# A change to a kernel

A Trainium2 kernel in raw Bass. Each change is traced through the code before it is run; then its result is given, and at the end why.

## The inputs

From the reference program:

~~~python
D_MODEL = 1024
BATCH = 1
SEQ = 256
DEPTH = 2
DEC_BATCH = 8
DEC_SEQ = 1
PAST_LEN = 1024
PAGE_SIZE = 128
N_POOL_LAYERS = (DEPTH + 1) // 2
N_NSA_LAYERS = DEPTH // 2
POOL_WINDOWS = (2, 4, 8, 16)
N_POOL_GROUPS = len(POOL_WINDOWS)
POOL_GROUP = D_MODEL // N_POOL_GROUPS
POOL_BUF = max(POOL_WINDOWS) - 1
N_HEADS = 16
HEAD_DIM = D_MODEL // N_HEADS
N_KV_HEADS = 4
GQA = N_HEADS // N_KV_HEADS
CMP_BLOCK = 32
SLC_BLOCK = 64
SLC_TOPK = 16
WINDOW = 512
Q_BLOCK = 64
N_BRANCH = 3
KV_W = N_KV_HEADS * HEAD_DIM
Q_W = N_HEADS * HEAD_DIM
NSA_IN_COLS = Q_W + 6 * KV_W + N_BRANCH * N_HEADS
FORCE_BONUS = 1000.0
D_FF = 3584
N_EXPERTS = 8
TOP_K = 2
EPS = 1e-6
NEG = -1e30
kernel_name = 'pool_nsa_hybrid_decode_step'
_drawn_inputs = setup_inputs
def setup_inputs(seed: int = 0) -> dict:
    key = jax.random.key(seed)
    k = jax.random.split(key, 24)
    f32 = jnp.float32
    n_pages = PAST_LEN // PAGE_SIZE
    n_used = DEC_BATCH * n_pages
    n_phys = n_used + n_used // 4
    win_buf = min(WINDOW, PAST_LEN)
    def nrm(kk, shape, s):
        return jax.random.normal(kk, shape, f32) * s
    page_table = jax.random.permutation(k[5], n_phys)[:n_used].astype(jnp.int32).reshape(DEC_BATCH, n_pages)
    return {
        'x_prompt': nrm(k[0], (BATCH, SEQ, D_MODEL), 1.0),
        'x_sample': nrm(k[1], (DEC_BATCH, DEC_SEQ, D_MODEL), 1.0),
        'state_pool': nrm(k[2], (N_POOL_LAYERS, DEC_BATCH, POOL_BUF, D_MODEL), 1.0),
        'cache_kv': nrm(k[3], (N_NSA_LAYERS, n_phys, PAGE_SIZE, 4, N_KV_HEADS, HEAD_DIM), 1.0),
        'state_win': nrm(k[4], (N_NSA_LAYERS, DEC_BATCH, win_buf, 2, N_KV_HEADS, HEAD_DIM), 1.0),
        'page_table': page_table,
        'norm_mix': 1.0 + nrm(k[6], (DEPTH, D_MODEL), 0.05),
        'w_pool': nrm(k[7], (N_POOL_LAYERS, N_POOL_GROUPS, POOL_GROUP, POOL_GROUP), POOL_GROUP ** -0.5),
        'pool_scale': 0.5 + nrm(k[8], (N_POOL_LAYERS, D_MODEL), 0.05),
        'w_nsa_in': nrm(k[9], (N_NSA_LAYERS, D_MODEL, NSA_IN_COLS), D_MODEL ** -0.5),
        'w_cmp_k': (1.0 + nrm(k[10], (N_NSA_LAYERS, CMP_BLOCK, N_KV_HEADS), 0.1)) / CMP_BLOCK,
        'w_cmp_v': (1.0 + nrm(k[11], (N_NSA_LAYERS, CMP_BLOCK, N_KV_HEADS), 0.1)) / CMP_BLOCK,
        'w_nsa_out': nrm(k[12], (N_NSA_LAYERS, Q_W, D_MODEL), Q_W ** -0.5),
        'norm_ffn': 1.0 + nrm(k[13], (DEPTH, D_MODEL), 0.05),
        'w_ffn_gate': nrm(k[14], (N_POOL_LAYERS, D_MODEL, D_FF), D_MODEL ** -0.5),
        'w_ffn_up': nrm(k[15], (N_POOL_LAYERS, D_MODEL, D_FF), D_MODEL ** -0.5),
        'w_ffn_down': nrm(k[16], (N_POOL_LAYERS, D_FF, D_MODEL), D_FF ** -0.5),
        'w_router': nrm(k[17], (N_NSA_LAYERS, D_MODEL, N_EXPERTS), D_MODEL ** -0.5),
        'w_moe_gate': nrm(k[18], (N_NSA_LAYERS, N_EXPERTS, D_MODEL, D_FF), D_MODEL ** -0.5),
        'w_moe_up': nrm(k[19], (N_NSA_LAYERS, N_EXPERTS, D_MODEL, D_FF), D_MODEL ** -0.5),
        'w_moe_down': nrm(k[20], (N_NSA_LAYERS, N_EXPERTS, D_FF, D_MODEL), D_FF ** -0.5),
        'norm_final': 1.0 + nrm(k[21], (D_MODEL,), 0.05),
    }
def setup_inputs(seed=0):
    import zlib
    import numpy as np
    out = dict(_drawn_inputs(seed))
    spreads = {}
    factors = {'w_cmp_k': 8.0, 'w_cmp_v': 6.163}
    for name, (base, spread) in spreads.items():
        noise = np.random.default_rng([zlib.crc32(name.encode()), seed]).standard_normal(out[name].shape)
        drawn = base * np.exp(spread * noise) if base else spread * noise
        out[name] = __import__('jax').numpy.asarray(drawn.astype(out[name].dtype))
    for name, factor in factors.items():
        out[name] = (out[name] * factor).astype(out[name].dtype)
    return out
~~~

## The kernel

This version passes the check below. Parts that the changes do not touch are left out, as marked.

~~~python
from contextlib import ExitStack
import numpy as np
import concourse.bass as bass
from concourse import mybir
F32 = mybir.dt.float32
I32 = mybir.dt.int32
ALU = mybir.AluOpType
ACT = mybir.ActivationFunctionType
AX = mybir.AxisListType.X
P = 128
D = 1024
NC = D // P
TP = 256
TS = 8
T = TP + TS
EPS = 1e-6
NEG = -1e30
POOL_WINDOWS = (2, 4, 8, 16)
POOL_BUF = 15
NH, NKV, GQA, HD = 16, 4, 4, 64
KVW = NKV * HD
QW = NH * HD
PAST = 1024
PAGE = 128
NPAGE = PAST // PAGE
CMP = 32
NCMP_P = TP // CMP
NCMP_D = PAST // CMP
SLC = 64
NSLC_D = PAST // SLC
WIN = 512
FORCE = 1000.0
SCALE = HD ** -0.5
DFF = 3584
NE = 8
FG = 512
NG = DFF // FG
FS = FG // P
NSLOT = 7
TILE = NC * FG
CAP = T // 3
NTC = 3
MAXI = NE + 8
EXPERT_TILES = 3 * NG
USES_BEFORE = 4
SLOPES = np.exp2(-8.0 * np.arange(1, NH + 1, dtype=np.float32) / NH).astype(np.float32)
# ... lines 47 to 85 left out
def const_columns():
    at, cols = 0, {}
    for name, a in constants().items():
        cols[name] = (at, a.shape[1])
        at += a.shape[1]
    return cols, at
class Steps:
    def __init__(self, eng, sem):
        self.eng, self.sem, self.n, self.per, self.it = eng, sem, 0, 0, None
    def __call__(self, ins):
        ins.then_inc(self.sem, 1)
        self.n += 1
    def settle(self):
        if self.it is None:
            self.eng.wait_ge(self.sem, self.n)
        else:
            self.eng.wait_ge(self.sem, self.it * self.per + self.n)
    def loop(self, it, per):
        self.it, self.per, self.start = it, per, self.n
    def end(self):
        assert self.n - self.start == self.per, (self.n - self.start, self.per)
        self.it = None
def bc(ap, axis, n):
    shape = list(ap.shape)
    shape.insert(axis, n)
    return ap.unsqueeze(axis).to_broadcast(shape)
def build(nc, x_prompt, x_sample, state_pool, cache_kv, state_win, page_table, norm_mix, w_pool, pool_scale,
# ... lines 113 to 117 left out
    with ctx:
        def sb(name, shape, dt=F32):
            return ctx.enter_context(nc.sbuf_tensor(name, shape, dt))
        def sem(name):
            return ctx.enter_context(nc.semaphore(name))
        mm = nc.tensor.matmul
        tr = nc.tensor.transpose
# ... lines 125 to 127 left out
        def K(name, rows=P):
            a, n = cols[name]
            return cst[0:rows, a:a + n]
        ident = K("ident")
        ones = K("ones")
        ring = sb("ring", [P, NSLOT, TILE])
        xT = sb("xT", [P, NC, T])
# ... lines 135 to 140 left out
        rms = sb("rms", [P, T])
        rstd = sb("rstd", [P, T])
        pages = sb("pages", [1, TS * NPAGE], I32)
        wn = sb("wn", [P, 2, NKV])
        wcT = sb("wcT", [NKV, 2, CMP])
        wkT = sb("wkT", [P, 2, 2, CMP])
        wb = sb("wb", [P, 2, NKV, 4])
        AR = 15800
        arena = sb("arena", [P, AR])
        banks = ctx.enter_context(nc.psum_tensor("banks", [P, 8, 512], F32))
        def carve(base, *sizes):
            out, at = [], 0
            for n in sizes:
                out.append(base[:, at:at + n])
                at += n
            assert at <= base.shape[1], (at, base.shape)
            return out
        early = ring[:, 5:7, :].rearrange("p s n -> p (s n)")
        x_nat_f, xs_nat, st_nat, wpool_f, stT_f = carve(early, 2 * D, D, D, 2 * D, NC * TS * POOL_BUF)
# ... lines 160 to 164 left out
        sq = sq_f.rearrange("p (c t) -> p c t", c=NC)
# ... lines 166 to 179 left out
        KC_, VC_, KS_, VS_, KW_, VW_ = range(6)
# ... lines 181 to 195 left out
        KT = kt_f.rearrange("p (s t) -> p s t", s=2)
# ... lines 197 to 200 left out
        PR = PR_f.rearrange("p (s r t) -> p s r t", s=4, r=2)
        PT = PT_f.rearrange("p (s t) -> p s t", s=3)
        pst = pst_f.rearrange("p (s n r) -> p s n r", s=4, n=4)
        NEG_MAX, SUM, INV_SUM, WEIGHT = range(4)
# ... lines 205 to 224 left out
        eps = sb("eps", [P, 1])
        consts_in, vecs_in, xin, xsin, states_in, wpool_in, router_in, wgates_in, wcmp_in, pages_in = (
            sem(n) for n in ("consts_in", "vecs_in", "xin", "xsin", "states_in", "wpool_in", "router_in", "wgates_in",
                             "wcmp_in", "pages_in"))
# ... lines 229 to 231 left out
        xt_ps, xt_act, xt_dve, st_ps, st_sb, vec_ps, vec_sb, wkT_ps, wkT_sb, wb_ready = (
            sem(n) for n in ("xt_ps", "xt_act", "xt_dve", "st_ps", "st_sb", "vec_ps", "vec_sb", "wkT_ps", "wkT_sb",
                             "wb_ready"))
        sq_ready, ms_ready, rms_ready, h_ready = (sem(n) for n in ("sq_ready", "ms_ready", "rms_ready", "h_ready"))
        po_ps, po_sb, pooled, mixed, pool_added = (sem(n) for n in ("po_ps", "po_sb", "pooled", "mixed", "pool_added"))
        gu_ps, silu_done, hid_done, down_ps, ffn_added = (sem(n) for n in (
            "gu_ps", "silu_done", "hid_done", "down_ps", "ffn_added"))
# ... lines 239 to 249 left out
        vcn_ps, vcn_sb, pdt_ps, pdt_sb, od_ps, od_sb, wo_ps, wo_added = (sem(n) for n in (
            "vcn_ps", "vcn_sb", "pdt_ps", "pdt_sb", "od_ps", "od_sb", "wo_ps", "wo_added"))
# ... lines 252 to 255 left out
        gt_ps, gt_sb, yn_sb, so_ps, so_added, yt_ps, yt_sb = (sem(n) for n in (
            "gt_ps", "gt_sb", "yn_sb", "so_ps", "so_added", "yt_ps", "yt_sb"))
# ... lines 258 to 263 left out
        N_PROJ = 21
        UNITS = 6 * TS
        def slot_view(s, shape):
            if shape == "up":
                return ring[:, s, :].rearrange("p (c f) -> p c f", c=NC)
            return ring[:, s, :].rearrange("p (q n) -> p q n", q=FS)
        def extra(s):
            return 16 if s in (O_TILE0 % NSLOT, (O_TILE0 + 1) % NSLOT) else 0
        def wait_tile(eng, t):
            eng.wait_ge(tile_in[t % NSLOT], 16 * (t // NSLOT + 1) + (16 if t >= O_TILE0 else 0))
        def wait_expert_tile(eng, i, j):
            s, u = j % NSLOT, j // NSLOT
            eng.wait_ge(tile_in[s], i * (16 * 3) + (16 * (USES_BEFORE + u + 1) + extra(s)))
        def ffn_tile(wg, wu, wd, j):
            g, kind = divmod(j, 3)
            if kind < 2:
                w = (wg, wu)[kind]
                return w.rearrange("(c p) f -> p c f", p=P)[:, :, g * FG:(g + 1) * FG], "up"
            return wd.rearrange("(q p) n -> p q n", p=P)[:, g * FS:(g + 1) * FS, :], "down"
        def kb_value(n):
            return sum(16 * (4 if m < 2 * TS else 9) for m in range(n % 3, n + 1, 3))
        GCOL = QW + 6 * KVW
# ... lines 286 to 288 left out
        def _(sp):
# ... lines 290 to 334 left out
            sp.wait_ge(pages_in, 16)
            def load_pages(b, half, dst, c0, c1, done):
                for n in range(4):
                    at = b * NPAGE + half * 4 + n
                    pid = sp.value_load(pages[0:1, at:at + 1], min_val=0, max_val=cache_kv.shape[1] - 1)
                    src = cache_kv[0, bass.ds(pid, 1)].rearrange("o t s k d -> (o t) (s k d)")
                    sp.dma_start(dst[:, n], src[:, c0:c1]).then_inc(done, 16)
            def expert_tile(i, j, weights):
                s = j % NSLOT
                if j >= NSLOT or not isinstance(i, int):
                    g, kind = divmod(j - NSLOT if j >= NSLOT else j + 2 * NSLOT, 3)
                    back = 0 if j >= NSLOT else NG
                    sp.wait_ge(mgu_ps if kind < 2 else mdn_ps, i * NG + (g + 1 - back))
                src, shape = ffn_tile(*weights, j)
                sp.dma_start(slot_view(s, shape), src).then_inc(tile_in[s], 16)
# ... lines 350 to 381 left out
            def dyn(w, e):
                return w[0, bass.ds(e, 1)].rearrange("o a b -> (o a) b")
# ... lines 384 to 397 left out
        def _(gp):
            for s, w in enumerate((w_cmp_k, w_cmp_v)):
                for q in range(4):
                    gp.dma_start(wn[CMP * q:CMP * (q + 1), s, :], w[0]).then_inc(wcmp_in, 16)
            with nc.allow_non_contiguous_dma(reason="256 numbers"):
                for s, w in enumerate((w_cmp_k, w_cmp_v)):
                    gp.dma_start(wcT[:, s, :], w[0].rearrange("c k -> k c")).then_inc(wcmp_in, 16)
            gp.dma_start(new_pool_sample[0, :, 0:POOL_BUF - 1], state_pool[0, :, 1:POOL_BUF]).then_inc(stored, 16)
            gp.wait_ge(po_sb, 2)
            gp.dma_start(new_pool_prompt[0, 0], pool_out[0:POOL_BUF, :]).then_inc(stored, 16)
            gp.dma_start(new_pool_sample[0, :, POOL_BUF - 1], pool_out[POOL_BUF:POOL_BUF + TS, :]).then_inc(stored, 16)
            gp.wait_ge(mixed, NC)
            gp.wait_ge(stored, 16 * 3)
            gp.memset(qz_f, 0.0).then_inc(qz_zero, 1)
            gp.memset(qa_f, 0.0).then_inc(qz_zero, 1)
            gp.memset(kcz_f, 0.0).then_inc(qz_zero, 1)
            gp.wait_ge(nat_act, 5)
            gp.wait_ge(nat_dve, 4)
            for j in range(2):
                rows = slice(j * P, (j + 1) * P)
                gp.dma_start(new_kv_prompt[0, 0, rows].rearrange("t s k d -> t (s k d)"), kvn[:, j, 0:4 * KVW]
                             ).then_inc(stored, 16)
                gp.dma_start(new_win_prompt[0, 0, rows].rearrange("t s k d -> t (s k d)"), kvn[:, j, 4 * KVW:]
                             ).then_inc(stored, 16)
            gp.dma_start(new_kv_sample[0].rearrange("b q s k d -> (b q) (s k d)"), kvs[0:TS, 0:4 * KVW]
                         ).then_inc(stored, 16)
            gp.dma_start(new_win_sample[0, :, WIN - 1].rearrange("b s k d -> b (s k d)"), kvs[0:TS, 4 * KVW:]
                         ).then_inc(stored, 16)
            gp.wait_ge(yt_sb, 6)
            gp.dma_start(y_prompt[0].rearrange("(j p) d -> p j d", p=P), yout[:, 0:2, :]).then_inc(stored, 16)
            gp.dma_start(y_sample.rearrange("b q d -> (b q) d"), yout[0:TS, 2, :]).then_inc(stored, 16)
        @block.tensor
        def _(pe):
            def norm_sums(k):
                for half in range(2):
                    pe.wait_ge(sq_ready, 2 * k + half + 1)
                    for c in range(4 * half, 4 * half + 4):
                        last = mm(banks[:, 7, 0:T], ones, sq[:, c], start=(c == 0), stop=(c == NC - 1))
                last.then_inc(ms_ready, 1)
            def h_chunk(k, c):
                pe.wait_ge(h_ready, NC * k + c + 1)
            def keep_clock(n, bank):
                for _ in range(n):
                    mm(banks[:, bank, :], ones, cst[:, 0:512], start=True, stop=True)
            pe.wait_ge(consts_in, 16)
            pe.wait_ge(xin, 16)
            pe.wait_ge(xsin, 16)
            for c in range(NC):
                for j in range(2):
                    tr(banks[:, c, j * P:(j + 1) * P], x_nat[:, j, c * P:(c + 1) * P], ident)
                tr(banks[:, c, TP:T], xs_nat[0:TS, c * P:(c + 1) * P], ident[0:TS, 0:TS]).then_inc(xt_ps, 1)
            pe.wait_ge(vecs_in, 6 * 16)
            pe.wait_ge(xt_dve, 3)
            tr(banks[:, 2, 0:48], vec_rows[:, :], ident[0:48, 0:48]).then_inc(vec_ps, 1)
            pe.wait_ge(xt_act, 4)
            norm_sums(0)
            pe.wait_ge(wcmp_in, 10 * 16)
            for a in range(2):
                last = mm(banks[:, 4, 64 * a:64 * (a + 1)], K("k_rows", NKV)[:, P * a:P * (a + 1)],
                          wcT[:, :, :].rearrange("k s c -> k (s c)"), start=True, stop=True)
            last.then_inc(wkT_ps, 1)
            n_state = TS * POOL_BUF
            pe.wait_ge(states_in, 16)
            for c in range(NC):
                last = tr(banks[:, c // 4, (c % 4) * n_state:(c % 4 + 1) * n_state],
                          st_nat[0:n_state, c * P:(c + 1) * P], ident[0:n_state, 0:n_state])
                if c % 4 == 3:
                    last.then_inc(st_ps, 1)
            pe.wait_ge(xt_dve, 4)
            for c in range(NC):
                h_chunk(0, c)
                last = tr(banks[0:POOL_BUF + TS, 5 + c // 4, (c % 4) * P:(c % 4 + 1) * P],
                          hT[:, c, TP - POOL_BUF:T], ident)
                if c % 4 == 3:
                    last.then_inc(po_ps, 1)
            pe.wait_ge(wpool_in, 4 * 16)
            pe.wait_ge(st_sb, 2)
            pe.wait_ge(vec_sb, 1)
            pe.wait_ge(wkT_sb, 1)
            pe.wait_ge(po_sb, 2)
            for g in range(4):
                pe.wait_ge(pooled, g + 1)
                for e in range(2):
                    for c in range(2):
                        last = mm(banks[:, 2 * g + e, 0:T], wpool[:, g, c, e * P:(e + 1) * P], pl[:, 2 * g + c],
                                  start=(c == 0), stop=(c == 1))
                    last.then_inc(mixed, 1)
            norm_sums(1)
            def dense_up(g):
                for s in range(FS):
                    u = FS * g + s
                    if u >= 2:
                        pe.wait_ge(hid_done, u - 1)
                    for kind in range(2):
                        t = 3 * g + kind
                        if s == 0:
                            wait_tile(pe, t)
                        w = slot_view(t % NSLOT, "up")
                        for c in range(NC):
                            if u == 0 and kind == 0:
                                h_chunk(1, c)
                            last = mm(banks[:, 2 * kind + u % 2, 0:T], w[:, c, s * P:(s + 1) * P], hT[:, c],
                                      start=(c == 0), stop=(c == NC - 1))
                    last.then_inc(gu_ps, 1)
            def dense_down(g):
                t = 3 * g + 2
                wait_tile(pe, t)
                pe.wait_ge(hid_done, FS * (g + 1))
                w = slot_view(t % NSLOT, "down")
                for d in range(NC):
                    u = NC * g + d
                    if u >= 4:
                        pe.wait_ge(ffn_added, u - 3)
                    for s in range(FS):
                        last = mm(banks[:, 4 + u % 4, 0:T], w[:, s, d * P:(d + 1) * P], hid[:, g % 2, s],
                                  start=(s == 0), stop=(s == FS - 1))
                    last.then_inc(down_ps, 1)
# ... lines 515 to 577 left out
            last.then_inc(cs_ps, 1)
            mm(banks[:, 2, 0:KVW], K("blk_of", NCMP_P), vcn_p[0:NCMP_P, :], start=True, stop=True).then_inc(rep_ps, 1)
            pe.wait_ge(qz_ready, 1)
            pe.wait_ge(wb_ready, 1)
            for r, kind in enumerate((KS_, KW_)):
                for a in range(2):
# ... lines 584 to 605 left out
            def unit_scores(n):
                b, u = divmod(n, 6)
                a, bank = (u % 2, u // 2) if u < 4 else (u - 4, 2)
                pe.wait_ge(kt_dve if n % 2 else kt_act, n // 2 + 1)
                if n == 4:
                    pe.wait_ge(vcz_ready, 2)
                mm(banks[:, bank, :], qz[:, a, b], KT[:, n % 2], start=(b == 0 and a == 0),
                   stop=(b == TS - 1 and a == 1), skip_group_check=True).then_inc(sc_done, 1)
            def compress_half(m, s):
                b, hf = divmod(m, 2)
# ... lines 616 to 627 left out
            def compressed_scores(b):
                pe.wait_ge(kc_sb, b + 1)
                for a in range(2):
                    last = mm(banks[:, 3, 32:32 + NCMP_D], qz[:, a, b], kcT[:, b % 2, a],
                              start=False, stop=(b == TS - 1 and a == 1), skip_group_check=True)
                last.then_inc(kc_used, 1)
# ... lines 634 to 649 left out
            pe.wait_ge(gates_ready, 1)
            mm(banks[:, 6, 64:112], K("spread_b", TS), gn[0:TS, 2, :], start=True, stop=True).then_inc(gd_ps, 1)
            pe.wait_ge(dec_read, 1)
            for b in range(TS):
# ... lines 654 to 658 left out
            pe.wait_ge(imp_in, 1)
            mm(banks[:, 6, 0:NSLC_D], K("same_kv"), sm16[:, 0:NSLC_D], start=True, stop=True).then_inc(imp_ps, 1)
            def where(n):
                m, r = divmod(n, 4)
                a, g = divmod(m, GQA)
                k2, i = divmod(r, 2)
                return m, a, g, k2, i, slice(HD * k2, HD * (k2 + 1))
            def prompt_scores(n):
                m, a, g, k2, i, half = where(n)
                if n >= 2:
                    pe.wait_ge(ps_in, n - 1)
                for r, kind in enumerate((KS_, KW_)):
                    last = mm(banks[:, 4 + n % 2, 256 * r:256 * r + P * (i + 1)], qT[half, a, g, i * P:(i + 1) * P],
                              zkv[half, 2 * kind + a, 0:P * (i + 1)], start=True, stop=True)
                last.then_inc(ps_ps, 1)
            def prompt_transposes(n):
                i = n % 2
                pe.wait_ge(pw_ready, n + 1)
                if n >= 2:
                    pe.wait_ge(pt_sb, n - 1)
                for r in range(2):
                    for t in range(i + 1):
                        at = (r * (i + 1) + t) * P
                        last = tr(banks[:, 2 + n % 2, at:at + P], PR[:, n % 4, r, t * P:(t + 1) * P], ident)
                last.then_inc(pt_ps, 1)
            def prompt_values(n):
# ... lines 685 to 697 left out
                last.then_inc(pv_done, 1)
            def decode_values(b, quarter):
                n = 2 * TS + b
                if quarter == 0:
# ... lines 702 to 715 left out
            def decode_outputs(b):
                pe.wait_ge(od_nat, b + 1)
                for a in range(2):
                    last = tr(banks[:, 6 + b % 2, KVW + NH * a:KVW + NH * (a + 1)], odn[0:NH, P * a:P * (a + 1)],
                              ident[0:NH, 0:NH])
                last.then_inc(odt_ps, 1)
# ... lines 722 to 752 left out
            for c in range(NC):
                if c >= 4:
                    pe.wait_ge(wo_added, c - 3)
                for m in range(8):
                    a, g = divmod(m, GQA)
# ... lines 758 to 761 left out
            norm_sums(3)
            pe.wait_ge(wo_added, 7)
            keep_clock(5, 6)
            for c in range(NC):
# ... lines 766 to 768 left out
                for c in range(NC):
                    last = mm(banks[0:CAP, 6, NE * j:NE * (j + 1)], hT[:, c, j * CAP:(j + 1) * CAP], router[:, c, :],
                              start=(c == 0), stop=(c == NC - 1))
            last.then_inc(lg_ps, 1)
            for w in range(6):
                j, hf = divmod(w, 2)
                for c in range(4):
                    last = tr(banks[0:CAP, w, c * P:(c + 1) * P], hT[:, 4 * hf + c, j * CAP:(j + 1) * CAP], ident)
                last.then_inc(xn_ps, 1)
            pe.wait_ge(rms_ready, 4)
            keep_clock(6, 7)
            pe.wait_ge(sel_ready, 1)
            for j in range(NTC):
                for q in range(j + 1):
                    mm(banks[0:CAP, 6, 32 + NE * j:32 + NE * (j + 1)],
                       K("before", CAP) if q == j else ones[0:CAP, 0:CAP], sel[0:CAP, q], start=(q == 0), stop=(q == j))
            for q in range(NTC):
                last = mm(banks[:, 6, 64:64 + NE], ones[0:CAP, :], sel[0:CAP, q], start=(q == 0), stop=(q == NTC - 1))
            last.then_inc(pos_ps, 1)
            def gather():
                for c in range(NC):
                    for j in range(NTC):
                        last = mm(banks[:, 6 + c // 4, (c % 4) * CAP:(c % 4 + 1) * CAP],
                                  xn[0:CAP, j, c * P:(c + 1) * P], Pm[0:CAP, j, :], start=(j == 0), stop=(j == NTC - 1))
                last.then_inc(xe_ps, 1)
# ... lines 794 to 800 left out
            def expert_up(i, g):
                if g == 0:
                    pe.wait_ge(xe_sb, i * 2 + 2)
                if g == 1:
                    pe.wait_ge(so_added, i * NC + NC)
                if g >= 2:
                    pe.wait_ge(mhid, i * NG + (g - 1))
                for kind in range(2):
                    wait_expert_tile(pe, i, 3 * g + kind)
# ... lines 810 to 815 left out
            def expert_down(i, g):
                wait_expert_tile(pe, i, 3 * g + 2)
                pe.wait_ge(mhid, i * NG + (g + 1))
                w = slot_view((3 * g + 2) % NSLOT, "down")
                for hf in range(2):
                    for s in range(FS):
                        last = mm(banks[0:CAP, 4 + hf, :], mh[:, g % 2, s], w[:, s, 512 * hf:512 * (hf + 1)],
                                  start=(g == 0 and s == 0), stop=(g == NG - 1 and s == FS - 1))
                last.then_inc(mdn_ps, 1)
            OUT_BANKS = (6, 7, 1, 3)
            with pe.Fori(0, count) as i:
# ... lines 827 to 840 left out
                for c in range(NC):
                    if c >= 4:
                        pe.wait_ge(so_added, i * NC + (NC + c - 3))
                    mm(banks[:, OUT_BANKS[c % 4], 0:T], ynat[0:CAP, c * P:(c + 1) * P], GT[0:CAP, :],
                       start=True, stop=True).then_inc(so_ps, 1)
            norm_sums(4)
            for c in range(NC):
                h_chunk(4, c)
            for w in range(6):
                j, hf = divmod(w, 2)
                rows = P if j < 2 else TS
                for c in range(4):
                    last = tr(banks[0:rows, w, c * P:(c + 1) * P], hT[:, 4 * hf + c, j * P:j * P + rows], ident)
                last.then_inc(yt_ps, 1)
        @block.scalar
        def _(act):
            fn = nc.scalar.activation
            def norm(k):
                for half in range(2):
                    fn(sq[:, 4 * half:4 * half + 4], xT[:, 4 * half:4 * half + 4], ACT.Square).then_inc(sq_ready, 1)
                act.wait_ge(ms_ready, k + 1)
                fn(rms[:, :], banks[:, 7, 0:T], ACT.Sqrt, bias=eps[:, 0:1], scale=1.0 / D).then_inc(rms_ready, 1)
            for c in range(1, NC, 2):
                act.wait_ge(xt_ps, c + 1)
                nc.scalar.copy(xT[:, c], banks[:, c, 0:T]).then_inc(xt_act, 1)
            act.wait_ge(xt_act, 4)
            act.wait_ge(xt_dve, 4)
            act.wait_ge(eps_ready, 1)
            norm(0)
            for hf in range(2):
                act.wait_ge(st_ps, hf + 1)
                nc.scalar.copy(stT_f[:, 480 * hf:480 * (hf + 1)], banks[:, hf, 0:480]).then_inc(st_sb, 1)
            for hf in range(2):
                act.wait_ge(po_ps, hf + 1)
                nc.scalar.copy(pool_out[0:POOL_BUF + TS, 512 * hf:512 * (hf + 1)],
                               banks[0:POOL_BUF + TS, 5 + hf, :]).then_inc(po_sb, 1)
            act.wait_ge(pool_added, NC)
            norm(1)
            for u in range(FS * NG):
                act.wait_ge(gu_ps, u + 1)
                if u >= 2:
                    act.wait_ge(hid_done, u - 1)
                fn(sg[:, u % 2], banks[:, u % 2, 0:T], ACT.Silu).then_inc(silu_done, 1)
            act.wait_ge(ffn_added, NC * NG)
            norm(2)
            for n in range(0, N_PROJ, 2):
                act.wait_ge(proj_ps, n + 1)
                if n < 12:
                    nc.scalar.copy(zkv[:, n], banks[:, n % 4, 0:T]).then_inc(proj_act, 1)
                elif n < 20:
                    nc.scalar.mul(qT[:, (n - 12) // GQA, (n - 12) % GQA], banks[:, n % 4, 0:T], SCALE).then_inc(proj_act, 1)
                else:
                    nc.scalar.copy(gz[0:48, :], banks[0:48, n % 4, 0:T]).then_inc(proj_act, 1)
            for w in range(0, 9, 2):
                act.wait_ge(nat_ps, w + 1)
                j, quad = divmod(w, 3)
                dst = kvn[:, j, 512 * quad:512 * (quad + 1)] if j < 2 else kvs[0:TS, 512 * quad:512 * (quad + 1)]
                nc.scalar.copy(dst, banks[0:(P if j < 2 else TS), 4 + w % 4, :]).then_inc(nat_act, 1)
            act.wait_ge(gates_ps, 1)
            fn(gn[:, 0:2], banks[:, 5, 0:96].rearrange("p (j n) -> p j n", j=2), ACT.Exp, scale=-1.0)
            fn(gn[0:TS, 2], banks[0:TS, 5, 96:144], ACT.Exp, scale=-1.0).then_inc(gate_e, 1)
            act.wait_ge(cs_in, 1)
            fn(pcp_f, pcp_f, ACT.Exp).then_inc(cs_exp, 1)
            for n in range(0, UNITS, 2):
                act.wait_ge(kt_ps, n + 1)
                if n >= 2:
                    act.wait_ge(sc_done, n - 1)
                nc.scalar.copy(KT[:, n % 2], banks[:, 4 + n % 2, :]).then_inc(kt_act, 1)
            act.wait_ge(pcT_ps, 1)
            nc.scalar.copy(pcT, banks[:, 7, 0:TP]).then_inc(pcT_sb, 1)
            act.wait_ge(dec_max, 1)
            fn(sc_c, sc_c, ACT.Exp, bias=sm[:, 0:1], accum_out=sm[:, 3:4]).then_inc(dec_exp, 1)
            for q in range(4):
                act.wait_ge(vcn_ps, q + 1)
# ... lines 915 to 917 left out
            fn(sc_s, sc_s, ACT.Exp, bias=sm[:, 1:2], accum_out=sm[:, 4:5])
            fn(sc_w, sc_w, ACT.Exp, bias=sm[:, 2:3], accum_out=sm[:, 5:6]).then_inc(dec_exp, 1)
            for q, dst in enumerate((PsT_f[:, 0:512], PsT_f[:, 512:1024], PwT_f)):
                act.wait_ge(pdt_ps, q + 1)
                nc.scalar.copy(dst, banks[:, q, :]).then_inc(pdt_sb, 1)
            act.wait_ge(pdt_ps, 4)
            nc.scalar.copy(PcT[0:NCMP_D, :], banks[0:NCMP_D, 3, 0:P]).then_inc(pdt_sb, 1)
            nc.scalar.copy(PnT_f[0:TS, :], banks[0:TS, 3, P:3 * P]).then_inc(pdt_sb, 1)
            for n in range(35):
                if n < 32:
# ... lines 928 to 933 left out
                if 2 <= n < 34:
# ... lines 935 to 937 left out
                    if q >= 3:
                        act.wait_ge(pv_done, q - 2)
                    nc.scalar.copy(PT[:, q % 3, 0:width], banks[:, 2 + q % 2, 0:width]).then_inc(pt_sb, 1)
                if n >= 6 and n % 4 == 2:
                    b = n // 4 - 1
                    act.wait_ge(od_ps, b + 1)
                    if b:
                        act.wait_ge(odt_ps, b)
                    nc.scalar.copy(odn[0:NH, :], banks[0:NH, 6 + b % 2, 0:KVW]).then_inc(od_nat, 1)
            act.wait_ge(wo_added, NC)
            norm(3)
            for w in range(0, 6, 2):
                act.wait_ge(xn_ps, w + 1)
                nc.scalar.copy(xn[0:CAP, w // 2, 0:512], banks[0:CAP, w, :]).then_inc(xn_act, 1)
            act.wait_ge(top_gap, 1)
            fn(one[0:CAP, 6:9], one[0:CAP, 6:9], ACT.Exp).then_inc(top_exp, 1)
            def xe_copies():
                for hf in range(2):
                    nc.scalar.copy(xe[:, 4 * hf:4 * hf + 4].rearrange("p c s -> p (c s)"),
                                   banks[:, 6 + hf, 0:4 * CAP]).then_inc(xe_sb, 1)
            act.wait_ge(table_ready, 1)
            count = act.value_load(n_items[0:1, 0:1], min_val=NE, max_val=MAXI)
            act.wait_ge(xe_ps, 1)
            xe_copies()
            with act.Fori(0, count) as i:
                for g in range(NG):
                    act.wait_ge(mgu_ps, i * NG + (g + 1))
                    if g:
                        act.wait_ge(mhid, i * NG + g)
                    fn(msg, banks[:, g % 2, 0:FS * CAP], ACT.Silu).then_inc(msilu, 1)
                act.wait_ge(mdn_ps, i * NG + NG)
                for hf in range(2):
                    nc.scalar.copy(ynat[0:CAP, 512 * hf:512 * (hf + 1)], banks[0:CAP, 4 + hf, :]).then_inc(yn_sb, 1)
                act.wait_ge(xe_ps, i + 2)
                xe_copies()
            act.wait_ge(so_added, count * NC + NC)
            norm(4)
            for w in range(0, 6, 2):
                act.wait_ge(yt_ps, w + 1)
                rows = P if w < 4 else TS
                nc.scalar.copy(yout[0:rows, w // 2, 0:512], banks[0:rows, w, :]).then_inc(yt_sb, 1)
        @block.vector
        def _(dve):
            V = nc.vector
            tt, ts, stt, red = V.tensor_tensor, V.tensor_scalar, V.scalar_tensor_tensor, V.tensor_reduce
            step = Steps(dve, dve_steps)
            def norm(k, v):
                dve.wait_ge(rms_ready, k + 1)
                step(V.reciprocal(rstd[:, :], rms[:, :]))
                step.settle()
                for c in range(NC):
                    stt(hT[:, c], xT[:, c], vecT[:, v, c:c + 1], rstd[:, :], ALU.mult, ALU.mult).then_inc(h_ready, 1)
            V.memset(eps[:, :], EPS).then_inc(eps_ready, 1)
            for c in range(0, NC, 2):
                dve.wait_ge(xt_ps, c + 1)
                V.tensor_copy(xT[:, c], banks[:, c, 0:T]).then_inc(xt_dve, 1)
            dve.wait_ge(vec_ps, 1)
            V.tensor_copy(vecT[:, :, :].rearrange("p v c -> p (v c)"), banks[:, 2, 0:48]).then_inc(vec_sb, 1)
            dve.wait_ge(vec_sb, 1)
            dve.wait_ge(xt_dve, 4)
            dve.wait_ge(xt_act, 4)
            norm(0, V_MIX0)
            dve.wait_ge(wkT_ps, 1)
            V.tensor_copy(wkT[:, :, :, :].rearrange("p a s c -> p (a s c)"), banks[:, 4, 0:128]).then_inc(wkT_sb, 1)
            tt(wb[:, :, :, :].rearrange("p s k n -> p (s k) n"),
               bc(wn[:, :, :].rearrange("p s k -> p (s k)"), 2, 4), bc(K("quarter"), 1, 8), ALU.mult).then_inc(wb_ready, 1)
            dve.wait_ge(h_ready, NC)
            dve.wait_ge(ms_ready, 1)
            h = hT[:, :, 0:TP]
            for src, dst, shift in ((h, s2, 1), (s2[:, 2:8], s4, 2), (s4[:, 2:6], s8, 4), (s8[:, 2:4], s16, 8)):
                step(tt(dst[:, :, shift:], src[:, :, shift:], src[:, :, 0:TP - shift], ALU.add))
                step(V.tensor_copy(dst[:, :, 0:shift], src[:, :, 0:shift]))
                step.settle()
            dve.wait_ge(st_sb, 2)
            for g, (s, w) in enumerate(zip((s2, s4[:, 0:2], s8[:, 0:2], s16), POOL_WINDOWS)):
                cs = slice(2 * g, 2 * g + 2)
# ... lines 1014 to 1022 left out
                stt(pl[:, cs, TP:T], ssum, 1.0 / w, hT[:, cs, TP:T], ALU.mult, ALU.subtract).then_inc(pooled, 1)
                dve.wait_ge(pooled, g + 1)
            for c in range(NC):
                dve.wait_ge(mixed, c + 1)
                stt(xT[:, c], banks[:, c, 0:T], vecT[:, V_POOL, c:c + 1], xT[:, c], ALU.mult, ALU.add
                    ).then_inc(pool_added, 1)
            dve.wait_ge(pool_added, NC)
            dve.wait_ge(po_ps, 2)
            norm(1, V_FFN0)
            def dense_adds(g):
                for d in range(NC):
                    u = NC * g + d
                    dve.wait_ge(down_ps, u + 1)
                    if g:
                        dve.wait_ge(ffn_added, u - NC + 1)
                    tt(xT[:, d], banks[:, 4 + u % 4, 0:T], xT[:, d], ALU.add).then_inc(ffn_added, 1)
            for g in range(NG + 1):
                if g < NG:
                    for s in range(FS):
# ... lines 1042 to 1046 left out
                if g:
                    dense_adds(g - 1)
            dve.wait_ge(ffn_added, NC * NG)
            norm(2, V_MIX1)
            def order_queries(q):
                wait_tile(dve, Q_TILE0 + q)
                src = slot_view(Q_SLOT0 + q, "up").rearrange("p c (k g d) -> p c k g d", k=2, g=GQA)
                dst = wq[q].rearrange("p (c g k d) -> p c g k d", c=NC, g=GQA, k=2)
                if q:
                    dve.wait_ge(wq_ready, 2)
                for k2 in range(2):
                    V.tensor_copy(dst[:, :, :, k2, :], src[:, :, k2]).then_inc(wq_ready, 1)
# ... lines 1059 to 1122 left out
            step.settle()
            tt(pc3, pc3, bc(spread[:, 0:32], 2, NCMP_P), ALU.subtract).then_inc(cs_in, 1)
            def repeat_values():
                dve.wait_ge(rep_ps, 1)
                for a in range(2):
                    src = bc(banks[:, 2, P * a:P * (a + 1)].rearrange("p (k d) -> p k d", k=2), 1, GQA)
                    mask = bc(K("head_of")[:, 8 * a:8 * (a + 1)].rearrange("p (g k) -> p g k", g=GQA), 3, HD)
                    tt(vcz[:, 4 * a:4 * (a + 1)].rearrange("p g (k d) -> p g k d", k=2), src, mask, ALU.mult
                       ).then_inc(vcz_ready, 1)
            def compressed_weights():
# ... lines 1133 to 1144 left out
                step.settle()
                tt(pc3, pc3, bc(spread[:, 0:32], 2, NCMP_P), ALU.mult).then_inc(cs_w, 1)
            for n in range(1, UNITS, 2):
                dve.wait_ge(kt_ps, n + 1)
# ... lines 1149 to 1183 left out
            dve.wait_ge(dec_read, 1)
            red(sm[:, 0:1], sc_c, AX, ALU.max, negate=True).then_inc(dec_max, 1)
            dve.wait_ge(gd_ps, 1)
            step(tt(gd, banks[:, 6, 64:112].rearrange("p (r h) -> p r h", r=3), bc(K("is_head"), 1, 3), ALU.mult))
# ... lines 1188 to 1211 left out
            step(red(sm[:, 1:2], sc_s, AX, ALU.max, negate=True))
            red(sm[:, 2:3], sc_w, AX, ALU.max, negate=True).then_inc(dec_max, 1)
            dve.wait_ge(dec_exp, 2)
            step(V.reciprocal(sm[:, 9:11], sm[:, 4:6]))
# ... lines 1216 to 1224 left out
            def head(n):
                m, r = divmod(n, 4)
                a, g = divmod(m, GQA)
                k2, i = divmod(r, 2)
                return (2 * a + k2) * GQA + g, i
            def prompt_max(n):
                hd, i = head(n)
                width = P * (i + 1)
                dve.wait_ge(ps_ps, n + 1)
                if n >= 4:
                    dve.wait_ge(pt_ps, n - 3)
                stt(PR[:, n % 4, :, 0:width], bc(K("dist_p")[:, TP - width:TP], 1, 2), float(SLOPES[hd]),
                    banks[:, 4 + n % 2, :].rearrange("p (r t) -> p r t", r=2)[:, :, 0:width], ALU.mult, ALU.add
                    ).then_inc(ps_in, 1)
                dve.wait_ge(ps_in, n + 1)
                red(pst[:, n % 4, NEG_MAX], PR[:, n % 4, :, 0:width], AX, ALU.max, negate=True).then_inc(ps_max, 1)
            def prompt_weights(n):
                hd, i = head(n)
                width = P * (i + 1)
                o = n % 4
                dve.wait_ge(ps_exp, n + 1)
                step(V.reciprocal(pst[:, o, INV_SUM], pst[:, o, SUM]))
                step.settle()
                step(tt(pst[:, o, WEIGHT], pst[:, o, INV_SUM],
                        gn[:, i, NH:3 * NH].rearrange("p (r h) -> p r h", r=2)[:, :, hd], ALU.mult))
                step.settle()
                tt(PR[:, o, :, 0:width], PR[:, o, :, 0:width], bc(pst[:, o, WEIGHT], 2, width), ALU.mult
                   ).then_inc(pw_ready, 1)
# ... lines 1253 to 1270 left out
            for c in range(NC):
                dve.wait_ge(wo_ps, c + 1)
                tt(xT[:, c], banks[:, 4 + c % 4, 0:T], xT[:, c], ALU.add).then_inc(wo_added, 1)
            dve.wait_ge(wo_added, NC)
            norm(3, V_FFN1)
            for w in range(1, 6, 2):
                dve.wait_ge(xn_ps, w + 1)
                V.tensor_copy(xn[0:CAP, w // 2, 512:1024], banks[0:CAP, w, :]).then_inc(xn_dve, 1)
            R = slice(0, CAP)
# ... lines 1280 to 1341 left out
            def code_of(i):
                return dve.value_load(items[0:1, i:i + 1] if isinstance(i, int) else items[0:1, bass.ds(i, 1)],
                                      min_val=0, max_val=3 * NE - 1)
            def places(code):
                for j in range(NTC):
                    last = ts(Pm[R, j], K("iota_s", CAP), posc[R, j, bass.ds(code, 1)], None, ALU.is_equal)
                last.then_inc(P_ready, 1)
# ... lines 1349 to 1375 left out
INPUTS = ["x_prompt", "x_sample", "state_pool", "cache_kv", "state_win", "page_table", "norm_mix", "w_pool",
          "pool_scale", "w_nsa_in", "w_cmp_k", "w_cmp_v", "w_nsa_out", "norm_ffn", "w_ffn_gate", "w_ffn_up",
          "w_ffn_down", "w_router", "w_moe_gate", "w_moe_up", "w_moe_down", "norm_final"]
OUTPUTS = [(1, TP, D), (TS, 1, D), (1, 1, POOL_BUF, D), (1, TS, POOL_BUF, D), (1, 1, TP, 4, NKV, HD),
           (1, TS, 1, 4, NKV, HD), (1, 1, TP, 2, NKV, HD), (1, TS, WIN, 2, NKV, HD)]
def kernel(**inputs):
# ... lines 1382 to 1385 left out
    for name in INPUTS:
        a = np.ascontiguousarray(inputs[name])
        arrays["in_" + name] = a
        args.append(nc.dram_tensor("in_" + name, a.shape, mybir.dt.from_np(a.dtype), kind="ExternalInput").ap())
    table = np.concatenate(list(constants().values()), axis=1)
    arrays["in_consts"] = table
    args.append(nc.dram_tensor("in_consts", table.shape, F32, kind="ExternalInput").ap())
    for i, shape in enumerate(OUTPUTS):
        args.append(nc.dram_tensor(f"out_{i}", shape, F32, kind="ExternalOutput").ap())
# ... lines 1395 to 1398 left out
~~~

## The check

Each version is built for the chip and then run in the instruction-level simulator with its race detector on. The run must end, and the outputs must be finite and agree with the reference within bounds. A version can fail by a data race, a semaphore race, a deadlock, NaN or inf, wrong values, a read of memory that it has not written, or a refusal by the build. The simulator fills memory that was never written with NaN and refuses most reads of bytes that still belong to an earlier tile.

## Change 1, to the kernel above

~~~diff
--- before.py
+++ after.py
@@ -429,10 +429,9 @@
         @block.tensor
         def _(pe):
             def norm_sums(k):
-                for half in range(2):
-                    pe.wait_ge(sq_ready, 2 * k + half + 1)
-                    for c in range(4 * half, 4 * half + 4):
-                        last = mm(banks[:, 7, 0:T], ones, sq[:, c], start=(c == 0), stop=(c == NC - 1))
+                for c in range(NC):
+                    pe.wait_ge(sq_ready, NC * k + c + 1)
+                    last = mm(banks[:, 0, 0:T], ones, sq[:, c], start=(c == 0), stop=(c == NC - 1))
                 last.then_inc(ms_ready, 1)
             def h_chunk(k, c):
                 pe.wait_ge(h_ready, NC * k + c + 1)
@@ -449,17 +448,11 @@
             pe.wait_ge(vecs_in, 6 * 16)
             pe.wait_ge(xt_dve, 3)
             tr(banks[:, 2, 0:48], vec_rows[:, :], ident[0:48, 0:48]).then_inc(vec_ps, 1)
-            pe.wait_ge(xt_act, 4)
             norm_sums(0)
-            pe.wait_ge(wcmp_in, 10 * 16)
-            for a in range(2):
-                last = mm(banks[:, 4, 64 * a:64 * (a + 1)], K("k_rows", NKV)[:, P * a:P * (a + 1)],
-                          wcT[:, :, :].rearrange("k s c -> k (s c)"), start=True, stop=True)
-            last.then_inc(wkT_ps, 1)
             n_state = TS * POOL_BUF
             pe.wait_ge(states_in, 16)
             for c in range(NC):
-                last = tr(banks[:, c // 4, (c % 4) * n_state:(c % 4 + 1) * n_state],
+                last = tr(banks[:, 1 + 2 * (c // 4), (c % 4) * n_state:(c % 4 + 1) * n_state],
                           st_nat[0:n_state, c * P:(c + 1) * P], ident[0:n_state, 0:n_state])
                 if c % 4 == 3:
                     last.then_inc(st_ps, 1)
@@ -473,7 +466,7 @@
             pe.wait_ge(wpool_in, 4 * 16)
             pe.wait_ge(st_sb, 2)
             pe.wait_ge(vec_sb, 1)
-            pe.wait_ge(wkT_sb, 1)
+            pe.wait_ge(xt_dve, 3)
             pe.wait_ge(po_sb, 2)
             for g in range(4):
                 pe.wait_ge(pooled, g + 1)
@@ -483,6 +476,12 @@
                                   start=(c == 0), stop=(c == 1))
                     last.then_inc(mixed, 1)
             norm_sums(1)
+            pe.wait_ge(wcmp_in, 10 * 16)
+            pe.wait_ge(pool_added, 5)
+            for a in range(2):
+                last = mm(banks[:, 4, 64 * a:64 * (a + 1)], K("k_rows", NKV)[:, P * a:P * (a + 1)],
+                          wcT[:, :, :].rearrange("k s c -> k (s c)"), start=True, stop=True)
+            last.then_inc(wkT_ps, 1)
             def dense_up(g):
                 for s in range(FS):
                     u = FS * g + s
@@ -500,6 +499,8 @@
                                       start=(c == 0), stop=(c == NC - 1))
                     last.then_inc(gu_ps, 1)
             def dense_down(g):
+                if g == 0:
+                    pe.wait_ge(wkT_sb, 1)
                 t = 3 * g + 2
                 wait_tile(pe, t)
                 pe.wait_ge(hid_done, FS * (g + 1))
@@ -775,7 +776,6 @@
                 for c in range(4):
                     last = tr(banks[0:CAP, w, c * P:(c + 1) * P], hT[:, 4 * hf + c, j * CAP:(j + 1) * CAP], ident)
                 last.then_inc(xn_ps, 1)
-            pe.wait_ge(rms_ready, 4)
             keep_clock(6, 7)
             pe.wait_ge(sel_ready, 1)
             for j in range(NTC):
@@ -855,34 +855,34 @@
         @block.scalar
         def _(act):
             fn = nc.scalar.activation
-            def norm(k):
-                for half in range(2):
-                    fn(sq[:, 4 * half:4 * half + 4], xT[:, 4 * half:4 * half + 4], ACT.Square).then_inc(sq_ready, 1)
+            def norm(k, added=None, base=0):
+                for c in range(NC):
+                    if added is None:
+                        act.wait_ge(xt_act if c % 2 else xt_dve, c // 2 + 1)
+                    else:
+                        act.wait_ge(added, base + (c + 1))
+                    fn(sq[:, c], xT[:, c], ACT.Square).then_inc(sq_ready, 1)
                 act.wait_ge(ms_ready, k + 1)
-                fn(rms[:, :], banks[:, 7, 0:T], ACT.Sqrt, bias=eps[:, 0:1], scale=1.0 / D).then_inc(rms_ready, 1)
+                fn(rms[:, :], banks[:, 0, 0:T], ACT.Sqrt, bias=eps[:, 0:1], scale=1.0 / D).then_inc(rms_ready, 1)
             for c in range(1, NC, 2):
                 act.wait_ge(xt_ps, c + 1)
                 nc.scalar.copy(xT[:, c], banks[:, c, 0:T]).then_inc(xt_act, 1)
-            act.wait_ge(xt_act, 4)
-            act.wait_ge(xt_dve, 4)
             act.wait_ge(eps_ready, 1)
             norm(0)
             for hf in range(2):
                 act.wait_ge(st_ps, hf + 1)
-                nc.scalar.copy(stT_f[:, 480 * hf:480 * (hf + 1)], banks[:, hf, 0:480]).then_inc(st_sb, 1)
+                nc.scalar.copy(stT_f[:, 480 * hf:480 * (hf + 1)], banks[:, 1 + 2 * hf, 0:480]).then_inc(st_sb, 1)
             for hf in range(2):
                 act.wait_ge(po_ps, hf + 1)
                 nc.scalar.copy(pool_out[0:POOL_BUF + TS, 512 * hf:512 * (hf + 1)],
                                banks[0:POOL_BUF + TS, 5 + hf, :]).then_inc(po_sb, 1)
-            act.wait_ge(pool_added, NC)
-            norm(1)
+            norm(1, pool_added)
             for u in range(FS * NG):
                 act.wait_ge(gu_ps, u + 1)
                 if u >= 2:
                     act.wait_ge(hid_done, u - 1)
                 fn(sg[:, u % 2], banks[:, u % 2, 0:T], ACT.Silu).then_inc(silu_done, 1)
-            act.wait_ge(ffn_added, NC * NG)
-            norm(2)
+            norm(2, ffn_added, NC * (NG - 1))
             for n in range(0, N_PROJ, 2):
                 act.wait_ge(proj_ps, n + 1)
                 if n < 12:
@@ -944,8 +944,7 @@
                     if b:
                         act.wait_ge(odt_ps, b)
                     nc.scalar.copy(odn[0:NH, :], banks[0:NH, 6 + b % 2, 0:KVW]).then_inc(od_nat, 1)
-            act.wait_ge(wo_added, NC)
-            norm(3)
+            norm(3, wo_added)
             for w in range(0, 6, 2):
                 act.wait_ge(xn_ps, w + 1)
                 nc.scalar.copy(xn[0:CAP, w // 2, 0:512], banks[0:CAP, w, :]).then_inc(xn_act, 1)
@@ -970,8 +969,7 @@
                     nc.scalar.copy(ynat[0:CAP, 512 * hf:512 * (hf + 1)], banks[0:CAP, 4 + hf, :]).then_inc(yn_sb, 1)
                 act.wait_ge(xe_ps, i + 2)
                 xe_copies()
-            act.wait_ge(so_added, count * NC + NC)
-            norm(4)
+            norm(4, so_added, count * NC)
             for w in range(0, 6, 2):
                 act.wait_ge(yt_ps, w + 1)
                 rows = P if w < 4 else TS
@@ -997,10 +995,6 @@
             dve.wait_ge(xt_dve, 4)
             dve.wait_ge(xt_act, 4)
             norm(0, V_MIX0)
-            dve.wait_ge(wkT_ps, 1)
-            V.tensor_copy(wkT[:, :, :, :].rearrange("p a s c -> p (a s c)"), banks[:, 4, 0:128]).then_inc(wkT_sb, 1)
-            tt(wb[:, :, :, :].rearrange("p s k n -> p (s k) n"),
-               bc(wn[:, :, :].rearrange("p s k -> p (s k)"), 2, 4), bc(K("quarter"), 1, 8), ALU.mult).then_inc(wb_ready, 1)
             dve.wait_ge(h_ready, NC)
             dve.wait_ge(ms_ready, 1)
             h = hT[:, :, 0:TP]
@@ -1029,6 +1023,10 @@
             dve.wait_ge(pool_added, NC)
             dve.wait_ge(po_ps, 2)
             norm(1, V_FFN0)
+            dve.wait_ge(wkT_ps, 1)
+            V.tensor_copy(wkT[:, :, :, :].rearrange("p a s c -> p (a s c)"), banks[:, 4, 0:128]).then_inc(wkT_sb, 1)
+            tt(wb[:, :, :, :].rearrange("p s k n -> p (s k) n"),
+               bc(wn[:, :, :].rearrange("p s k -> p (s k)"), 2, 4), bc(K("quarter"), 1, 8), ALU.mult).then_inc(wb_ready, 1)
             def dense_adds(g):
                 for d in range(NC):
                     u = NC * g + d
~~~

### Trace

1. Hunks in order.
 - `norm_sums`: PSUM bank 7 becomes bank 0; `sq_ready` goes from 2 to 8 counts per norm.
 - Start of the tensor block: `xt_act` wait removed, wkT matmuls (bank 4) removed.
 - State transposes move from banks 0, 1 to banks 1, 3.
 - Before the mixed matmuls: `wkT_sb` wait becomes `xt_dve` 3.
 - wkT matmuls return after `norm_sums(1)`, behind `pool_added` 5.
 - `dense_down(0)` waits for `wkT_sb`.
 - `rms_ready` 4 wait before `keep_clock(6, 7)` removed.
 - Scalar `norm`: eight squares, each behind its chunk's count; Sqrt reads bank 0; state copies read banks 1, 3; calls get `pool_added`, `ffn_added` base 48, `wo_added`, `so_added` base `count * NC`.
 - Vector: wkT copy and `wb` move after `norm(1, V_FFN0)`.

2. Counts of `sq_ready`. Writer: one increment per `fn(sq[:, c], ...)`, 8 per norm. Reader: `NC * k + c + 1`. k=0 gives 1..8, k=2 gives 17..24, k=4 gives 33..40. The semaphore ends at 40 after five norms, so every wait is met by the matching square. Only the scalar engine increments it. No printed line elsewhere waits on `sq_ready`; the omitted lines cannot be inspected for one.

3. Norm 0, does each square see its xT chunk? c=0 waits `xt_dve` 1, c=1 `xt_act` 1, c=4 `xt_dve` 3, c=7 `xt_act` 4. Vector copies chunks 0, 2, 4, 6 in that order and scalar copies 1, 3, 5, 7, so `c // 2 + 1` names the right copy. The same-engine read after write on scalar is covered by the `xt_act` wait.

4. Bank 0 at norm 0. It held x chunk 0, read by the copy that raises `xt_dve` to 1; the first sums matmul waits for `sq_ready` 1, behind that copy, and PE already waited for `xt_dve` 3. The Sqrt reads bank 0 after `ms_ready` 1. The next writer of bank 0 is the mixed matmul g=0, e=0. It waits for `pooled` 1, which vector gives after `norm(0, V_MIX0)` waited for `rms_ready` 1. The read is closed before the overwrite.

5. State transposes, banks 1 and 3. Was xT chunk 1 or 3 still being copied out? `norm_sums(0)` waits up to `sq_ready` 8, and square 7 waited for `xt_act` 4, square 6 for `xt_dve` 4. So all eight banks are drained despite the removed `xt_act` wait. Indices: c=0..3 gives bank 1, c=4..7 gives bank 3, columns up to 480; the copies read `1 + 2 * hf`, 0:480. These match. Bank 2, with the vector rows, is not touched. Mixed matmuls to banks 1 and 3 follow `st_sb` 2, to bank 2 `vec_sb` 1, to banks 5 and 6 `po_sb` 2; banks 4 and 7 were drained above.

6. Norm 1. Square c waits `pool_added` c+1, and vector adds in chunk order into `xT[:, c]`, so the read has its last write. `norm_sums(1)` c=0 waits `sq_ready` 9, hence `pool_added` 1, the read of bank 0. While vector reads banks 1..7, PE writes bank 0: no shared bank. Afterwards `dense_up(0)` u=0 writes bank 0 only after `h_chunk(1, 0)`, `h_ready` 9, which follows `rms_ready` 2.

7. wkT move. Bank 4 held mixed chunk 4, read by the add making `pool_added` 5. That closes it. Vector reads columns 0:128 after `wkT_ps` 1. The next printed writer of bank 4 is `dense_down`, which waits for `wkT_sb` 1 before its matmuls; `dense_up` uses banks 0..3. Could this cycle? PE needs `wcmp_in` 160 (8 + 2 DMAs, independent) and `pool_added` 5; vector waits `wkT_ps` after norm 1, which needs only sums already issued before wkT. Then vector goes on to the hidden-unit products. `dense_down(0)` waits for a copy that precedes them. No cycle. `wb` is written from `wn`, whose loads PE's `wcmp_in` wait covered through `wkT_ps`; its consumer waits for `wb_ready` 1.

8. Norm 2. Base `8 * 6 = 48`, waits 49..56. Adds are numbered u = 8g + d, so g=6, d=0 gives 49 and d=7 gives 56: the final contribution of each chunk. Bank 0 was last used by gate u=26; its Silu precedes the squares, and vector's product for it precedes `ffn_added` 49 through `hid_done`. The call of `norm_sums(2)` and what stands between it and the projections lie in omitted lines; projection 0 uses bank 0 by `n % 4`, and must read hT, which depends on the Sqrt.

9. Norm 3. Waits `wo_added` 1..8, in chunk order of the vector loop. `keep_clock(5, 6)` follows `wo_added` 7, the reader of bank 6. Is the dropped `rms_ready` 4 needed by `keep_clock(6, 7)`? It protected the sums in bank 7; these are now in bank 0. Bank 7's last reader is wo chunk 7, `wo_added` 8, behind `sq_ready` 32. But transposes w=0 now overwrite bank 0 where the sums stood. They read hT of norm 3, written after `rms_ready` 4. The wait at lines 766 to 768 is omitted, though the logits matmuls before them read the same hT. Bank 0's earlier attention users are partly omitted (`prompt_values`), but the Wo products need those results.

10. Norm 4. Is `count * NC + c + 1` the last iteration's chunk c? In-loop outputs wait `i * NC + (NC + c - 3)` for c ≥ 4, so chunk c of trip i is number `(i + 1) * NC + c + 1`. For i = count − 1 this is `count * NC + c + 1`; c=7 gives the removed total. Correct. Output banks are 6, 7, 1, 3, so bank 0 is free of outputs; its gate values were read by Silu before the scalar loop ended. The output transposes to bank 0 follow `h_chunk(4, 7)`.

11. Storage of `sq`. Squares now start while PE may still read `pl`, `hid`, the attention outputs or `ynat`, `GT`. Does `sq` share bytes with one of them? The carve lists are omitted. Vector's `ms_ready` 1 before pooling hints that `s2`..`s16` may share with `sq`; their reads end before the first `pool_added`. For the PE operands nothing printed decides it. Between norms, each first square follows the preceding scalar wait on `ms_ready`, so the sums' reads of `sq` are over.

12. Operands: ACT Square on a [128, 264] slice, PE to one bank with 264 fp32 columns, in bounds. The forecast is a pass. The riskiest new access is the sums in bank 0, closed by the `rms_ready` wait before any hT write; the residual risk is an omitted overlap of `sq` with operands PE still reads, which would be a data race.

Verdict before the run: it passes the check (chance of passing: 73 in 100).

### Result

The version passed the check.

## Why change 1 passed

A near version failed with a data race:

~~~text
PsumBankConflict: PSUM bank conflict (core 0): DVE READ(banks) and the earlier PE WRITE(banks) both use PSUM bank 7, partitions 0-31, and nothing orders them: the earlier instruction is PE instruction #66 and engine DVE is only synchronized with PE instructions through #65.
Prior Instruction I-2525 :  PE Matmult wait:S[sq_ready]>=9 out=[dt.float32@banks_set+3584:[[4096, 128], [1, 264]]] in=[dt.float32@arena_set:[[15800, 128], [1, 264]], dt.float32@cst_set+128:[[2805, 128], [1, 128]]] start_tensor_calc=True stop_tensor_calc=False tile_size=(128, 128) tile_position=(0, 0) 
[cut]
~~~

From that version to this one:

~~~diff
--- before.py
+++ after.py
@@ -432,5 +432,5 @@
                 for c in range(NC):
                     pe.wait_ge(sq_ready, NC * k + c + 1)
-                    last = mm(banks[:, 7, 0:T], ones, sq[:, c], start=(c == 0), stop=(c == NC - 1))
+                    last = mm(banks[:, 0, 0:T], ones, sq[:, c], start=(c == 0), stop=(c == NC - 1))
                 last.then_inc(ms_ready, 1)
             def h_chunk(k, c):
@@ -449,10 +449,9 @@
             pe.wait_ge(xt_dve, 3)
             tr(banks[:, 2, 0:48], vec_rows[:, :], ident[0:48, 0:48]).then_inc(vec_ps, 1)
-            pe.wait_ge(xt_act, 4)
             norm_sums(0)
             n_state = TS * POOL_BUF
             pe.wait_ge(states_in, 16)
             for c in range(NC):
-                last = tr(banks[:, c // 4, (c % 4) * n_state:(c % 4 + 1) * n_state],
+                last = tr(banks[:, 1 + 2 * (c // 4), (c % 4) * n_state:(c % 4 + 1) * n_state],
                           st_nat[0:n_state, c * P:(c + 1) * P], ident[0:n_state, 0:n_state])
                 if c % 4 == 3:
@@ -778,5 +777,4 @@
                     last = tr(banks[0:CAP, w, c * P:(c + 1) * P], hT[:, 4 * hf + c, j * CAP:(j + 1) * CAP], ident)
                 last.then_inc(xn_ps, 1)
-            pe.wait_ge(rms_ready, 4)
             keep_clock(6, 7)
             pe.wait_ge(sel_ready, 1)
@@ -866,5 +864,5 @@
                     fn(sq[:, c], xT[:, c], ACT.Square).then_inc(sq_ready, 1)
                 act.wait_ge(ms_ready, k + 1)
-                fn(rms[:, :], banks[:, 7, 0:T], ACT.Sqrt, bias=eps[:, 0:1], scale=1.0 / D).then_inc(rms_ready, 1)
+                fn(rms[:, :], banks[:, 0, 0:T], ACT.Sqrt, bias=eps[:, 0:1], scale=1.0 / D).then_inc(rms_ready, 1)
             for c in range(1, NC, 2):
                 act.wait_ge(xt_ps, c + 1)
@@ -874,5 +872,5 @@
             for hf in range(2):
                 act.wait_ge(st_ps, hf + 1)
-                nc.scalar.copy(stT_f[:, 480 * hf:480 * (hf + 1)], banks[:, hf, 0:480]).then_inc(st_sb, 1)
+                nc.scalar.copy(stT_f[:, 480 * hf:480 * (hf + 1)], banks[:, 1 + 2 * hf, 0:480]).then_inc(st_sb, 1)
             for hf in range(2):
                 act.wait_ge(po_ps, hf + 1)
~~~

The tightest spot is norm 1. Each square now waits only for its own chunk, `act.wait_ge(added, base + (c + 1))`, so `norm_sums(1)` can issue its first matmul at `sq_ready` 9, once `pool_added` is 1. Vector may then still be reading mixed chunks 1 to 7, which lie in banks 1 to 7 by `banks[:, 2 * g + e, 0:T]`.

The line that holds is `mm(banks[:, 0, 0:T], ones, sq[:, c], ...)`. Bank 0 held mixed chunk 0, and its read is the very add that raises `pool_added` to 1. The Sqrt reads the same `banks[:, 0, 0:T]`.

The near version wrote `banks[:, 7, 0:T]`. Its message names a PE matmul waiting `sq_ready` >= 9 with `start_tensor_calc=True`, the c = 0 sum of norm 1, against a DVE read of bank 7, partitions 0-31. DVE was synchronized only through PE #65, and the sum is #66. The printed PE code puts 24 + 1 + 8 + 8 + 8 + 16 = 65 instructions before that sum, so #65 is the last mixed matmul. The read is therefore the add of chunk 7, `banks[:, c, 0:T]` at c = 7, the last of eight; the printed part of the message gives no id for it.

The deciding rule stands in the message and in the PSUM page: two engines on one bank and 32-partition quadrant need an order, and one engine here is a writer. How this version behaves on a chip is not run.

The trace in hindsight. The forecast was right. Step 6 decided it: `sq_ready` 9 implies `pool_added` 1, "the read of bank 0", while vector is still in banks 1..7. That is the difference from the near version that the message turns on (the diff also moves the state transposes and drops two waits), though the trace did not say that bank 7 would have collided.



Steps 8 and 9 rested partly on left-out lines, for the call of `norm_sums(2)`, the wait before the logits and the attention users of bank 0. Step 11 left open whether `sq` shares bytes with operands PE still reads. The passing run reported no race there in the simulator, but the carve lists remain unprinted.

To carry over. When a wait for a whole phase is split into waits per chunk, check that the PSUM bank written after the first chunk's count is already freed (in norm 1 by this chunk's own read), not one a later chunk still reads.
